# A change to a kernel

A Trainium2 kernel in Tile. Each change is traced through the code before it is run; then its result is given, and at the end why.

## The inputs

From the reference program:

~~~python
D_MODEL = 1024
BATCH = 1
SEQ = 2048
DEPTH = 1
SSM_WIDTH = D_MODEL // 2
SSM_GROUP = 16
SSM_GROUPS = SSM_WIDTH // SSM_GROUP
SSM_STATE = 64
ATTN_HEADS = 8
ATTN_HEAD_DIM = 64
ATTN_WIDTH = ATTN_HEADS * ATTN_HEAD_DIM
Q_BLOCK = 128
LN_EPS = 1e-5
DEEPNORM_ALPHA = (2.0 * DEPTH) ** 0.25
DEEPNORM_BETA = (8.0 * DEPTH) ** -0.25
IN_SPLITS = (SSM_WIDTH, SSM_WIDTH, ATTN_WIDTH, ATTN_WIDTH, ATTN_WIDTH, ATTN_HEADS,
             ATTN_WIDTH, D_MODEL, D_MODEL)
IN_COLS = sum(IN_SPLITS)
kernel_name = "hybrid_s5_fox_gated_deepnorm"
~~~

The reference program's inputs, by name, type and shape:

~~~text
x: float32 [1, 2048, 1024]
c: float32 [1, 1024]
w_ada: float32 [1, 1024, 3072]
b_ada: float32 [1, 3072]
w_in: float32 [1, 1024, 5128]
b_f: float32 [1, 8]
lam_re: float32 [1, 32, 64]
lam_im: float32 [1, 32, 64]
log_dt: float32 [1, 32]
ssm_b_re: float32 [1, 32, 64, 16]
ssm_b_im: float32 [1, 32, 64, 16]
ssm_c_re: float32 [1, 32, 16, 64]
ssm_c_im: float32 [1, 32, 16, 64]
ssm_d: float32 [1, 512]
w_glu: float32 [1, 512, 1024]
w_proj_ssm: float32 [1, 512, 1024]
w_proj_attn: float32 [1, 512, 1024]
w_out: float32 [1, 1024, 1024]
ln_g: float32 [1, 1024]
ln_b: float32 [1, 1024]
~~~

## The kernel

This version passes the check below. Parts that the changes do not touch are left out, as marked.

~~~python
from contextlib import ExitStack
import concourse.bass as bass
import concourse.tile as tile
from concourse import mybir
from concourse._compat import with_exitstack
from concourse.masks import make_identity
F32 = mybir.dt.float32
F32R = mybir.dt.float32r
I32 = mybir.dt.int32
AF = mybir.ActivationFunctionType
ALU = mybir.AluOpType
AX = mybir.AxisListType
PSUM = bass.MemoryType.PSUM
S = 2048
D = 1024
NW = 4
WT = 512
KD = D // 128
# ... lines 19 to 34 left out
class Model:
    LAT = dict(pe=dict(dve=230, act=270, pool=260, pe=0), dve=dict(pe=190, act=150, pool=130, dve=125),
               act=dict(pe=190, dve=198, pool=110, act=0), pool=dict(pe=190, dve=155, act=175, pool=100))
    def lat(self, e, by):
        return self.LAT.get(e, {}).get(by, 70.0)
    def __init__(self):
        self.t = dict(pe=0.0, dve=0.0, act=0.0, pool=0.0, sp=0.0, dma=0.0)
        self.wr, self.ac = {}, {}
        self.slots, self.count = {}, {}
        self.held = []
    def tile(self, pool, shape, dtype, tag=None, bufs=1, name=None):
        if tag is None:
            return pool.tile(shape, dtype, name=name)
        n = self.count.get((id(pool), tag), 0)
        self.count[id(pool), tag] = n + 1
        key = (id(pool), tag, n % bufs)
        old = self.slots.get(key)
        if old is not None:
            self.settle((), (old,))
        t = pool.tile(shape, dtype, tag=tag, bufs=bufs, name=name)
        self.slots[key] = t.tensor.name
        self.ac[t.tensor.name] = {"sp" if e == "in" else e: end for e, end in self.ac.get(old, {}).items()}
        return t
    @staticmethod
    def aps(kw):
        rd, wt = [], []
        for k, v in kw.items():
            if isinstance(v, bass.AP) and v.space != bass.MemoryType.DRAM:
                (wt if k in ("out", "accum_out") else rd).append(v.tensor.name)
        return rd, wt
    def deps(self, e, kw):
        rd, wt = self.aps(kw)
# ... lines 67 to 71 left out
        for n in wt:
            for by, end in self.ac.get(n, {}).items():
                if by not in (e, "in") or (by == "in" and e != "sp"):
                    r = max(r, end + self.lat(e, by))
            if e == "sp":
                r = max(r, self.ac.get(n, {}).get("sp", 0.0) + self.lat(e, e))
        return r
    def cost(self, e, op, kw):
        o = kw.get("out")
        n = 1
        for d in o.shape[1:]:
            n *= d
        if e == "pe":
            if op == "transpose":
                return n * 0.835
            if kw["rhs"].dtype == F32R:
# ... lines 88 to 108 stand in the diff
        c, r = self.cost(e, op, kw), self.deps(e, kw)
        if e == "sp":
            dram = any(isinstance(v, bass.AP) and v.space == bass.MemoryType.DRAM for v in kw.values())
            self.t["sp"] = max(self.t["sp"], r) + (470 if dram else 640)
# ... lines 113 to 116 left out
        rd, wt = self.aps(kw)
# ... lines 118 to 122 left out
    def settle(self, rd, wt, dma=False):
        for h in [h for h in self.held if any(n in h[2] for n in rd)
                  or any(n in h[1] or (not dma and n in h[2]) for n in wt)]:
            if h in self.held:
                self.release(h)
    def release(self, h):
        self.held.remove(h)
# ... lines 130 to 134 left out
    def merge(self, streams):
        live = [[g, 0.0] for g in streams]
        def pump(e):
            try:
                e[1] = next(e[0])
            except StopIteration:
                live.remove(e)
# ... lines 142 to 158 left out
class Engine:
    def __init__(self, model, name, eng):
        self.m, self.name, self.eng = model, name, eng
    def __getattr__(self, op):
        fn = getattr(self.eng, op)
        def call(**kw):
            self.m.settle(*self.m.aps(kw), dma=self.name == "sp")
            self.m.run(self.name, op, kw)
            return fn(kw["out"], 0.0) if op == "memset" else fn(**kw)
        return call
    def when(self, **kw):
        d = self.m.deps(self.name, kw)
        return d if self.name in ("pe", "sp") else max(d, self.m.t[self.name])
    def soon(self, op, /, **kw):
        yield self.when(**kw)
        getattr(self, op)(**kw)
    def later(self, op, /, **kw):
        rd, wt = self.m.aps(kw)
        self.m.settle(rd, wt, dma=True)
        self.m.held.append((self.m.deps(self.name, kw), rd, wt, lambda: getattr(self, op)(**kw)))
@with_exitstack
def hybrid_layer(ctx: ExitStack, tc: tile.TileContext, x, c, w_ada, b_ada, w_in, b_f, lam_re, lam_im,
# ... lines 181 to 184 left out
    T = M.tile
    pe, dve, act, pool, sp = (Engine(M, n, e) for n, e in (
        ("pe", nc.tensor), ("dve", nc.vector), ("act", nc.scalar), ("pool", nc.gpsimd), ("sp", nc.sync)))
    def scratch(name, shape):
        if scr is not None and name in scr:
            return scr[name]
        return nc.dram_tensor(name, shape, F32, kind="Internal").ap()
# ... lines 192 to 206 left out
    def pl(es, name, bufs=1, **kw):
        return es.enter_context(tc.tile_pool(name=name, bufs=bufs, reuse_waits="tile", **kw))
# ... lines 209 to 220 left out
    psp = pl(ctx, "psp", space=PSUM)
# ... lines 222 to 237 left out
    def ps_tile(n=[0]):
        n[0] += 1
        tag, bufs = (("acc", 1) if n[0] % 4 == 0 else ("sc", 3))
        return T(psp, [128, 512], F32, tag=tag, bufs=bufs, name="pp")
    def pt_tile():
        return T(psp, [128, 512], F32, tag="pt", bufs=2, name="pt")
# ... lines 244 to 250 stand in the diff
        return raw
    def split_wide(raw, n):
        hi = T(wpa, [128, KD, 264], F32R, tag="hi", bufs=2, name="hi")
# ... lines 254 to 259 left out
    def rstd_of(p, mv, n):
        vr = T(p, [128, n], F32, tag="vr", bufs=2, name="vr")
        sq = T(p, [128, n], F32, tag="sq", bufs=2, name="sq")
        rs = T(p, [128, n], F32, tag="rs", bufs=2, name="rs")
        yield from dve.soon("tensor_scalar", out=vr, in0=mv[:, :, 1], scalar1=EPS, scalar2=None, op0=ALU.add)
# ... lines 265 to 271 left out
        dve.tensor_scalar(out=sq, in0=sq, scalar1=-0.5, scalar2=1.5, op0=ALU.mult, op1=ALU.add)
# ... lines 273 to 275 left out
        nm = T(p, [128, n], F32, tag="nm", bufs=2, name="nm")
        dve.scalar_tensor_tensor(out=nm, in0=mv[:, :, 0], scalar=-1.0, in1=rs, op0=ALU.mult, op1=ALU.mult)
        return rs, nm
    done = dict(ln=[0] * NW, mods=0, tr=0, lo=0, w=0)
    def until(f):
        return lambda: 0.0 if f() else None
    def modulation():
        cth = adp.tile([128, KD], F32, name="cth")
        act.activation(out=cth, in_=cact, func=AF.Tanh, scale=0.5)
        one = adp.tile([128, 1], F32, name="one")
        act.activation(out=one, in_=ident[:, 0:1], func=AF.Sqrt)
        dve.tensor_scalar(out=cth, in0=cth, scalar1=1.0, scalar2=0.5, op0=ALU.add, op1=ALU.mult)
        dve.tensor_mul(out=cact, in0=cact, in1=cth)
        dve.tensor_scalar(out=bt[:, 8:16], in0=bt[:, 8:16], scalar1=1.0, scalar2=None, op0=ALU.add)
        prs = []
        def products(kt):
            wt = wts[kt]
            pr = T(adp, [128, 2, 256], F32, tag="pr", bufs=2, name="pr")
            for i in range(2):
                yield from act.soon("activation", out=pr[:, i], in_=wt[:, 6 + i], func=AF.Identity,
                                    scale=cact[:, 6 + i:7 + i])
            yield from pool.soon("tensor_add", out=pr[:, 0], in0=pr[:, 0], in1=pr[:, 1])
            prs.append(pr)
        yield until(lambda: units)
        yield from products(0)
        for kt in range(KD):
# ... lines 302 to 305 left out
            for k in range(1, 6):
                dve.scalar_tensor_tensor(out=acc, in0=wt[:, k], scalar=cact[:, k:k + 1], in1=acc, op0=ALU.mult,
                                         op1=ALU.add)
# ... lines 309 to 315 left out
            accs.append((acc, prs.pop(0)[:, 0]))
    accs = []
    def modulation_columns():
        m2 = mods.rearrange("p (a k) -> p a k", k=KD)
        b2 = bt.rearrange("p (a k) -> p a k", k=KD)
        for kt in range(KD):
            yield until(lambda: accs)
            ab = accs.pop(0)
            ps = bg_tile()
# ... lines 325 to 330 left out
            yield from dve.soon("tensor_reduce", out=o, in_=ps[:, 0:256].rearrange("p (a b) -> p a b", b=128),
                                axis=AX.X, op=ALU.add)
            dve.tensor_add(out=o, in0=o, in1=b2[:, 0:2, kt])
            done["mods"] = kt + 1
    def column_sums(acc, n, c0):
        for g in range(n // 512):
# ... lines 337 to 342 left out
            dve.tensor_reduce(out=o, in_=ps.rearrange("p (a b) -> p a b", b=128), axis=AX.X, op=ALU.add)
        e = c0 + n // 128
        dve.tensor_add(out=mods[:, c0:e], in0=mods[:, c0:e], in1=bt[:, c0:e])
    def load_ada(kt):
# ... lines 347 to 351 left out
        wts.append(wt)
    def load_w(kt):
        raw = T(adp, [128, 512], F32, tag="wk", bufs=4, name="wk")
        sp.later("dma_start", out=raw, in_=w_in2[kt * 128:(kt + 1) * 128, C_XS:C_XS + 512])
        wrows.append(raw)
    wts, wrows, xq, lo_q = [], [], [], []
    def load_x(i):
# ... lines 359 to 363 left out
        xq.append(xt)
    def normalized():
        for w in range(NW):
            yield until(lambda: len(xq) >= 4 and done["mods"] >= (0, 7, 8, 8)[w])
            xts = [xq.pop(0) for _ in range(4)]
            mv = T(lnp, [128, 4, 2], F32, tag="mv", bufs=2, name="mv")
            for i in range(4):
                st = T(lnp, [128, 2, 6], F32, tag="bst", bufs=2, name="bst")
                for hf in range(2):
                    yield from dve.soon("bn_stats", out=st[:, hf, :], in_=xts[i][:, hf * 512:(hf + 1) * 512])
                dve.bn_aggr(out=mv[:, i, :], in_=st)
            rs, nm = yield from rstd_of(lnp, mv, 4)
            for i in range(4):
                if w == 0 and i % 2:
                    yield from dve.soon("tensor_scalar", out=xts[i], in0=xts[i], scalar1=rs[:, i:i + 1],
                                        scalar2=nm[:, i:i + 1], op0=ALU.mult, op1=ALU.add)
                    continue
                yield from act.soon("activation", out=xts[i], in_=xts[i], func=AF.Identity, scale=rs[:, i:i + 1],
                                    bias=nm[:, i:i + 1])
            units.append(xts)
    units = []
    def modulated():
        for w in range(NW):
            yield until(lambda: len(units) > w)
            xts = units[w]
            for kt in range(KD):
# ... lines 390 to 395 left out
                if w == 2 and kt == 0:
                    esad.close()
                    utq = pl(esl, "ut23")
                    for w_ in range(2, 4):
                        uh.append([utq.tile([128, WT], F32R, name=f"uh{w_}_{k}") for k in range(KD)])
                        ul.append([utq.tile([128, WT], F32R, name=f"ul{w_}_{k}") for k in range(KD)])
                yield until(lambda: done["lo"] >= 8 * w + kt - 1)
                ut = T(lnp, [128, WT], F32, tag="u", bufs=2, name="u")
                yield from act.soon("activation", out=ut, in_=pt, func=AF.Identity, scale=mods[:, 8 + kt:9 + kt],
                                    bias=mods[:, kt:kt + 1])
                if w == 0:
                    act.activation(out=uh[0][kt], in_=pt, func=AF.Identity, scale=mods[:, 8 + kt:9 + kt],
                                   bias=mods[:, kt:kt + 1])
                lo_q.append((w, kt, ut))
# ... lines 410 to 412 left out
    def low_parts():
        for n in range(32):
            yield until(lambda: lo_q)
            w, kt, ut = lo_q.pop(0)
# ... lines 417 to 421 left out
    def first_weights():
        yield until(lambda: units)
        for kt in range(KD):
            raw = wrows.pop(0)
# ... lines 426 to 434 left out
    def phase_1a():
        wx = [(ws[0], 0), (ws[0], 128), (ws[1], 0), (ws[1], 128)]
        raw, wv = None, []
        for w in range(NW):
            for ms in (((0, 1, 2, 3),) if w < 3 else ((0, 1), (2, 3))):
                pss = {m: ps_tile() for m in ms}
                for kt in range(KD):
                    yield until(lambda: done["ln"][w] > kt and done["w"] > kt)
                    for m in ms:
# ... lines 444 to 449 left out
                        if kt == KD - 1:
                            if m % 2 == 0:
                                st = T(stg, [128, 2, 512], F32, tag="st", bufs=2, name="st")
                            xs = st[:, m % 2].rearrange("p (j c) -> p j c", j=CL)
# ... lines 454 to 461 left out
                if w == 3:
                    if ms[0] == 0:
                        wv.append(split_wide(raw, 256))
                        raw = load_wide(C_V + 256, 264)
                    else:
                        wv.append(split_wide(raw, 264))
                        raw = load_wide(C_K, 256)
        for ch in range(2):
            hi, lo = wv[ch]
            n = 256 + 8 * ch
            for tt in range(16):
                w, o = tt // 4, (tt % 4) * 128
# ... lines 474 to 480 left out
                st = T(stg, [128, 2, 512], F32, tag="st", bufs=2, name="st")[:, 0].rearrange("p (h a d) -> p h a d", h=4, a=2)
                pv = ps[:, 0:256].rearrange("p (h d) -> p h d", d=DH)
                act.activation(out=st[:, :, 0, :].bitcast(F32R), in_=pv, func=AF.Copy)
                dve.tensor_sub(out=st[:, :, 1, :].bitcast(F32R), in0=pv, in1=st[:, :, 0, :])
                sp.later("dma_start", out=v_sc[ch * 4:(ch + 1) * 4, tt * 128:(tt + 1) * 128, :]
                         .rearrange("h t e -> t h e"), in_=st.rearrange("p h a d -> p h (a d)"))
                if ch:
                    dve.tensor_add(out=fz[:, tt, :], in0=ps[:, 256:264], in1=bfb)
            if ch == 0:
                wk.append(split_wide(raw, 256))
# ... lines 491 to 518 left out
    def projections():
# ... lines 520 to 526 left out
        for j, (kind, m, col) in enumerate(jobs):
# ... lines 528 to 533 left out
            for w in range(NW):
# ... lines 535 to 544 left out
                if kind in "qk":
                    sc = 0.125 if kind == "q" else 1.0
                    st = T(stg, [128, 2, 512], F32, tag="st", bufs=2, name="st")
# ... lines 548 to 557 left out
                else:
                    st = T(stg, [128, 2, 512], F32, tag="st", bufs=2, name="st")
# ... lines 560 to 570 left out
    def forget_bias():
        with ExitStack() as es:
# ... lines 573 to 593 left out
            for w in range(NW):
# ... lines 595 to 599 left out
                kw = dict(out=row, data0=one, data1=ps[0:8, :], op0=ALU.mult, op1=ALU.add,
                          initial=0.0 if prev is None else prev[:, 511:512])
# ... lines 602 to 606 left out
    def gate():
        with ExitStack() as es:
            gp = pl(es, "gp", side="right")
            acc = gp.tile([128, D], F32, name="gacc")
            for k in range(KD):
# ... lines 612 to 617 left out
                else:
                    yield from dve.soon("scalar_tensor_tensor", out=acc, in0=wt, scalar=cact[:, k:k + 1], in1=acc,
                                        op0=ALU.mult, op1=ALU.add)
# ... lines 621 to 623 left out
    def ssm_params():
        with ExitStack() as es:
# ... lines 626 to 634 left out
            lr, li = t32(), t32()
            ldt = p.tile([32, 1], F32, name="ldt")
            sp.dma_start(out=lr, in_=lam_re[0])
            sp.dma_start(out=li, in_=lam_im[0])
# ... lines 639 to 641 left out
            act.activation(out=mag, in_=lr, func=AF.Exp, scale=ldt)
            dve.tensor_scalar(out=arg, in0=li, scalar1=ldt, scalar2=None, op0=ALU.mult)
            def rnd(o, i, scale):
                dve.tensor_scalar(out=o, in0=i, scalar1=scale, scalar2=12582912.0, op0=ALU.mult, op1=ALU.add)
                dve.tensor_scalar(out=o, in0=o, scalar1=-12582912.0, scalar2=None, op0=ALU.add)
            qn, r, a, b = t32(), t32(), t32(), t32()
            rnd(qn, arg, 1.0 / PI_2)
            dve.scalar_tensor_tensor(out=r, in0=qn, scalar=-PI_A, in1=arg, op0=ALU.mult, op1=ALU.add)
            dve.scalar_tensor_tensor(out=r, in0=qn, scalar=-PI_B, in1=r, op0=ALU.mult, op1=ALU.add)
            dve.scalar_tensor_tensor(out=r, in0=qn, scalar=-PI_C, in1=r, op0=ALU.mult, op1=ALU.add)
            rnd(a, qn, 0.25)
            dve.scalar_tensor_tensor(out=qn, in0=a, scalar=-4.0, in1=qn, op0=ALU.mult, op1=ALU.add)
# ... lines 654 to 656 left out
            def horner(o, co):
                dve.tensor_scalar(out=o, in0=r2, scalar1=co[0], scalar2=co[1], op0=ALU.mult, op1=ALU.add)
                for k in co[2:]:
                    dve.tensor_mul(out=o, in0=o, in1=r2)
                    dve.tensor_scalar(out=o, in0=o, scalar1=k, scalar2=None, op0=ALU.add)
# ... lines 662 to 669 left out
            dve.tensor_scalar(out=a, in0=a, scalar1=-1.0, scalar2=1.0, op0=ALU.mult, op1=ALU.add)
            dve.tensor_scalar(out=b, in0=b, scalar1=-0.5, scalar2=1.0, op0=ALU.mult, op1=ALU.add)
# ... lines 672 to 687 left out
            lin(den, lr, lr, li, li, False)
            dve.reciprocal(out=den, in_=den)
            dve.tensor_scalar(out=am, in0=pr[1], scalar1=-1.0, scalar2=None, op0=ALU.add)
            lin(cr, am, lr, pi[1], li, False)
            lin(ci, pi[1], lr, am, li, True)
# ... lines 693 to 736 left out
            with ExitStack() as es2:
# ... lines 738 to 747 left out
                for o, m_, x_, op in ((0, bs, bw, ALU.add), (1, bw, bs, ALU.subtract)):
# ... lines 749 to 790 left out
    sq = dict(a=0, b=0, c=0, d=0, e=0, r=0, x=0, t=0, ready=False, st={})
    esss = ExitStack()
    def side():
        yield until(lambda: done.get("wide"))
# ... lines 795 to 810 left out
    def stage_l():
        yield until(lambda: sq["ready"])
        p = sq["p"]
        for g in range(NG):
# ... lines 815 to 820 left out
            sq["st"][g] = dict(pk=pk, xr=xr)
    def stage_a():
        yield until(lambda: sq["ready"])
        p, sign = sq["p"], sq["sign"]
        for g in range(NG):
            yield until(lambda: g in sq["st"] and sq["b"] >= g)
            d = sq["st"][g]
# ... lines 828 to 859 left out
                                              (sn, (sa, cb), (ca, sb), "tensor_add")):
                yield from pool.soon("tensor_mul", out=o, in0=p1, in1=q1)
                yield from pool.soon("tensor_mul", out=ta, in0=p2, in1=q2)
                yield from pool.soon(op, out=o, in0=o, in1=ta)
# ... lines 864 to 872 stand in the diff
            ol = T(p, [128, 128], F32R, tag="ol", bufs=2, name="ol")
            xh = T(p, [128, NCH], F32R, tag="xh", bufs=2, name="xh")
            xl = T(p, [128, NCH], F32R, tag="xl", bufs=2, name="xl")
            yield from act.soon("activation", out=xh, in_=d["xr"], func=AF.Copy)
# ... lines 877 to 885 left out
            act.activation(out=ih, in_=ps[:, 128:256], func=AF.Copy)
            act.activation(out=ohv, in_=so, func=AF.Copy)
            yield dve.when(in_=ps)
            dve.tensor_copy(out=kd, in_=ps[0:16, 0:128])
# ... lines 890 to 895 stand in the diff
            yield from pool.soon("tensor_sub", out=olv, in0=so, in1=f32(ohv))
            d["o"] = (oh, ol)
            yield dve.when(out=k_)
            dve.tensor_copy(out=kh[:, 112:240].bitcast(F32R), in_=kd)
# ... lines 900 to 907 left out
    def stage_t():
        for g in range(NG):
            yield until(lambda: g in sq["st"] and "tx" in sq["st"][g] and sq["d"] >= g - 1)
            p, d = sq["p"], sq["st"][g]
# ... lines 912 to 921 left out
    def swap(o, i):
        yield act.when(out=o, in_=i)
        for a, b in ((0, 64), (64, 0)):
# ... lines 925 to 933 stand in the diff
            sw = T(p, [128, NCH], F32, tag="sw", bufs=1, name="sw")
# ... lines 935 to 940 stand in the diff
            rho = d["pk"][:, 146:147].to_broadcast([128, NCH])
            yield from dve.soon("tensor_tensor_scan", out=gs, data0=rho, data1=m1, initial=0.0,
                                op0=ALU.mult, op1=ALU.add)
# ... lines 944 to 946 left out
    def stage_r():
        for g in range(NG):
            yield until(lambda: g in sq["st"] and "g" in sq["st"][g])
            p, d = sq["p"], sq["st"][g]
# ... lines 951 to 962 left out
            sq["r"] = g + 1
            yield from act.soon("activation", out=sh[:, 1:NCH], in_=m1[:, 0:n], func=AF.Copy)
            yield from dve.soon("tensor_sub", out=sl[:, 1:NCH], in0=m1[:, 0:n], in1=f32(sh[:, 1:NCH]))
# ... lines 966 to 974 stand in the diff
            mm3(Y, d["o"], d["s"], False, True)
            del sq["st"][g]
            sq["d"] = g + 1
            q2 = T(p, [128, NCH], F32, tag="q2", bufs=1, name="q2")
            y2 = T(p, [128, NCH], F32, tag="y2", bufs=2, name="y2")
            yield from act.soon("activation", out=q2, in_=Y, func=AF.Square, scale=0.044715 ** 0.5)
# ... lines 981 to 986 stand in the diff
    rounds = [(h, p_) for h in range(NH) for p_ in range(8)]
    RING = 6
    def load_keys():
# ... lines 990 to 1009 left out
    def pools():
        nonlocal atp, bgp
        yield until(lambda: done.get("ssm"))
# ... lines 1013 to 1019 left out
        yield until(lambda: done.get("proj"))
# ... lines 1021 to 1026 left out
        atp = pl(esat, "atp", side="right")
        done["at"] = done["bg"] = True
    atp = bgp = None
    NCK = 24
    WR = 10
    ck = dict(tiles={}, jobs=0)
    def weight_chunks():
        order = [(w_glu, 4 + i // 2 if i % 2 == 0 else i // 2) for i in range(8)]
        order += [(w_proj_ssm, i) for i in range(8)] + [(w_proj_attn, i) for i in range(8)]
        yield until(lambda: done.get("bg"))
        raws = []
        def load():
            if order:
                src, i = order.pop(0)
                raw = T(bgp, [128, 4, 128], F32, tag="wraw", bufs=2, name="wraw")
                sp.later("dma_start", out=raw, in_=src[0][:, i * 128:(i + 1) * 128].rearrange("(k p) n -> p k n", p=128))
                raws.append(raw)
        load()
        for n in range(NCK):
            yield until(lambda: n < WR or n - WR in ck["free"])
            load()
            raw = raws.pop(0)
# ... lines 1049 to 1053 left out
            ck["tiles"][n] = (hi, lo)
    ck["free"] = set()
    def mm4(ps, n, bh, bl, o=slice(None)):
        hi, lo = ck["tiles"][n]
# ... lines 1058 to 1065 left out
    def inputs():
        yield until(lambda: done.get("bg"))
# ... lines 1068 to 1070 left out
        def load():
            kind, w, kt = order.pop(0)
# ... lines 1073 to 1080 left out
            raws.append((kind, w, kt, rv))
        def there():
            kind, w, kt = order[0]
            return kind == "y" or (kind == "h" and w < done.get("glu", 0)) or (kind == "o" and w < done.get("oz", 0))
        while order or raws:
# ... lines 1086 to 1090 left out
            kind, w, kt, rv = raws.pop(0)
# ... lines 1092 to 1094 left out
            yield until(lambda: done.get("used", 0) >= len(act_in) - 2)
# ... lines 1096 to 1106 left out
            hs.append(hi)
            lq.append(lo)
    sides, side_q = [], []
    def load_side():
        kind, w, m = sides.pop(0)
# ... lines 1112 to 1120 left out
        side_q.append(zt)
    def next_side():
        while sides and live["zt"] < 3 and len(side_q) < 2:
            if sides[0][0] == "o" and (done.get("used", 0) < 8 or stop < 3):
                break
            load_side()
        return side_q.pop(0)
    posts = []
    live = dict(bg=0, zt=0)
    def finish():
        while not done.get("posts"):
            yield until(lambda: posts or done.get("posts"))
            if posts:
                yield from posts.pop(0)
    def background():
# ... lines 1136 to 1138 left out
        def gated(w, m, pa, pb, zt):
            th = T(bgp, [128, 512], F32, tag="th", bufs=2, name="th")
            yield from act.soon("activation", out=th, in_=pb, func=AF.Tanh, scale=0.25)
            yield from dve.soon("scalar_tensor_tensor", out=th, in0=th, scalar=1.0, in1=pa, op0=ALU.add, op1=ALU.mult)
            live["bg"] -= 2
# ... lines 1144 to 1149 left out
        def ssm_part(w, m, ps, zt):
            yield from dve.soon("scalar_tensor_tensor", out=zt, in0=zt, scalar=1.0, in1=ps, op0=ALU.add, op1=ALU.mult)
            live["bg"] -= 1
            live["zt"] -= 1
            sp.later("dma_start", out=ms_sc[m * 128:(m + 1) * 128, w * WT:(w + 1) * WT], in_=zt)
        def merged(u, ps, zt):
# ... lines 1156 to 1158 left out
            yield from dve.soon("scalar_tensor_tensor", out=gt, in0=gt, scalar=1.0, in1=ps[:, 0:256], op0=ALU.add,
                                op1=ALU.mult)
            live["bg"] -= 1
# ... lines 1162 to 1165 left out
            mg[u].append((mh, ml))
        for w in range(NW):
            yield until(lambda: ("y", w) in act_in)
            bh, bl = act_in["y", w]
            for m in range(4):
                yield until(lambda: live["bg"] == 0 and (side_q or live["zt"] < 3))
                zt = next_side()
                live["bg"] += 2
                pb, pa = bg_tile(), bg_tile()
                yield until(lambda: 2 * m + 1 in ck["tiles"])
# ... lines 1176 to 1179 left out
                posts.append(gated(w, m, pa, pb, zt))
            done["used"] = done.get("used", 0) + 1
        for w in range(NW):
            yield until(lambda: ("h", w) in act_in)
            bh, bl = act_in["h", w]
            for m in range(8):
                yield until(lambda: live["bg"] < 2 and (side_q or live["zt"] < 3))
                zt = next_side()
                live["bg"] += 1
                ps = bg_tile()
                yield until(lambda: 8 + m in ck["tiles"])
                yield from mm4(ps, 8 + m, bh, bl)
                if w == NW - 1:
                    ck["free"].add(8 + m)
                posts.append(ssm_part(w, m, ps, zt))
            done["used"] += 1
        for u in range(8 if stop >= 3 else 0):
# ... lines 1197 to 1201 left out
            for m in range(8):
                yield until(lambda: live["bg"] < 4 and (side_q or live["zt"] < 3)
                            and 8 * u + m - MR < done.get("mused", 0))
                zt = next_side()
                live["bg"] += 1
                ps = bg_tile(m)
                yield until(lambda: 16 + m in ck["tiles"])
                yield from mm4(ps[:, 0:256], 16 + m, bh, bl, o)
                posts.append(merged(u, ps, zt))
            if u % 2:
                done["used"] += 1
        yield until(lambda: live["bg"] == 0)
# ... lines 1214 to 1219 left out
    exps = []
    def scores():
        fds = {}
        yield until(lambda: done.get("at"))
# ... lines 1224 to 1226 left out
        def diag(r):
            h, p_ = rounds[r]
            fd = T(atp, [128, 2, 128], F32, tag="fd", bufs=3, name="fd")
# ... lines 1230 to 1233 left out
        for r, (h, p_) in enumerate(rounds):
            yield until(lambda: done.get("tt", 0) >= r - 2)
# ... lines 1236 to 1238 left out
            if at["n"] < 4 * NH and at["n"] <= 4 * h + p_ // 2 + 2 and (at["n"] - RING) // 4 < (done.get("tt", 0)) // 8:
# ... lines 1240 to 1242 left out
                diag(r)
            qd = at["q"].pop(r)
            srow = T(atp, [128, 2, S], F32, tag="srow", bufs=3, name="srow")
# ... lines 1246 to 1253 stand in the diff
                i = 2 * p_ + qb
                slot = 0
                for b in range(nb):
                    n = min(512, keys - 512 * b)
                    if n == 512 and qb == 0 and b == nb - 1:
                        n = 384
                    ks, fb = at["k"][h, b], at["f"][h, b]
                    ps = T(psp, [128, 512], F32, tag="sc", bufs=3, name="sc")
                    yield pe.when(out=ps, a=qd, b=ks)
                    for a in range(2):
                        pe.matmul(out=ps[:, 0:n], lhsT=qd[:, a, qb * 128:(qb + 1) * 128], rhs=ks[:, 0:n],
                                  start=(a == 0), stop=(a == 1))
                    off = min(512, 128 * i - 512 * b)
                    for c0, c1, bias in ((0, off, fb[:, 0:max(off, 1)]), (off, off + 128, fds[r][:, qb, :])):
                        if c1 > c0 and c1 <= 512:
                            dve.tensor_tensor_reduce(out=srow[:, qb, 512 * b + c0:512 * b + c1], in0=ps[:, c0:c1],
                                                     in1=bias, scale=1.0, scalar=-3.0e38, op0=ALU.subtract,
# ... lines 1271 to 1277 stand in the diff
    def keys_wait(r):
        if (at["n"] - RING) // 4 < done.get("tt", 0) // 8 or at["n"] < RING:
            load_keys()
        return rounds[r][0] * 4 + rounds[r][1] // 2 < at["n"]
    def exponentials():
        while True:
# ... lines 1284 to 1296 stand in the diff
                    dve.tensor_reduce(out=li[:, :, 0], in_=ls[:, :, 0:j + 1], axis=AX.X, op=ALU.add)
                    dve.reciprocal(out=li[:, :, 0], in_=li[:, :, 0])
                else:
                    dve.reciprocal(out=li[:, :, 0], in_=ls[:, :, 0])
                dve.tensor_scalar(out=lb, in0=li.to_broadcast([128, 2, 64]), scalar1=4.0, scalar2=None, op0=ALU.mult)
    def weights_times_v():
# ... lines 1303 to 1308 stand in the diff
            pend, t, acc, first = [], 0, None, True
            pt = None
            while t < nt or pend:
                rt = rp = None
                if t < nt and len(pend) < 3:
                    if pt is None:
                        pt = pt_tile()
                    rt = pe.when(out=pt, in_=srow)
                if pend:
                    if acc is None:
                        acc = T(psp, [128, 512], F32, tag="acc", bufs=1, name="acc")
                    rp = pe.when(out=acc, a=pend[0][1], b=pend[0][2], c=lb)
                r_ = min(v for v in (rt, rp) if v is not None)
                yield r_
                if rp is None or (rt is not None and rt <= rp):
                    last = t == nt - 1
                    ph = T(atp, [128, 512], F32R, tag="ph", bufs=3, name="ph")
                    plo = T(atp, [128, 512], F32R, tag="pl", bufs=3, name="pl")
                    for kt in range(2):
                        for qb in range(2):
                            if last and kt > qb:
                                continue
                            o, c0 = (2 * t + kt) * 128, ((kt ^ last) * 2 + qb) * 128
                            pe.transpose(out=pt[:, c0:c0 + 128], in_=srow[:, qb, o:o + 128], identity=ident)
# ... lines 1333 to 1338 left out
                    pend.append((t, ph, plo))
# ... lines 1340 to 1343 left out
                else:
                    t_, ph, plo = pend.pop(0)
                    if first:
                        for qb in range(2):
                            pe.transpose(out=acc[0:64, 256 + qb * 128:256 + (qb + 1) * 128], in_=lb[:, qb, :],
# ... lines 1349 to 1356 left out
            done["tt"] = r + 1
            o = T(atp, [64, 512], F32, tag="oo", bufs=2, name="oo")
            ol = T(atp, [64, 256], F32, tag="ot", bufs=2, name="ot")
            act.activation(out=o, in_=acc[0:64, :], func=AF.Copy)
            act.activation(out=ol, in_=acc[64:128, 0:256], func=AF.Copy)
            fins.append((r, o, ol, za))
        yield until(lambda: done.get("fins", 0) == len(rounds))
# ... lines 1364 to 1366 left out
    fins = []
    def normalize():
        while done.get("fins", 0) < len(rounds):
            yield until(lambda: fins)
            r, o, ol, za = fins.pop(0)
# ... lines 1372 to 1380 left out
            done["fins"] = r + 1
    def output():
        yield until(lambda: done.get("at", 0) is None)
# ... lines 1384 to 1388 left out
        def load(k):
# ... lines 1390 to 1392 left out
            raws.append(raw)
# ... lines 1394 to 1406 left out
        for k in range(KD):
            raw = raws.pop(0)
# ... lines 1409 to 1413 left out
                load(k + 3)
        gtb, lgb, lbb = rows
        done["rows"] = lgb, lbb
# ... lines 1417 to 1422 stand in the diff
                o = slice(i * 128, (i + 1) * 128)
                for hf in range(2):
                    cs = slice(hf * 512, (hf + 1) * 512)
                    ps = ps_tile()
                    for kt in range(KD):
# ... lines 1428 to 1433 left out
                        if i and hf:
                            done["mused"] = done.get("mused", 0) + 1
                    dve.tensor_mul(out=rt[:, cs], in0=ps, in1=gtb[:, cs])
                    dve.scalar_tensor_tensor(out=rt[:, cs], in0=xt[:, cs], scalar=ALPHA, in1=rt[:, cs],
                                             op0=ALU.mult, op1=ALU.add)
                    tails.append((t0, rt, cs))
    tails = []
    ctx_r = ExitStack()
    def tail():
        for n in range(16):
            yield until(lambda: tails)
            fin = done["fin"]
            st = T(fin, [128, 2, 6], F32, tag="st3", bufs=2, name="st3")
            mv = T(fin, [128, 1, 2], F32, tag="mv3", bufs=2, name="mv3")
            for hf in range(2):
                yield until(lambda: tails)
                t0, rt, cs = tails.pop(0)
                yield from dve.soon("bn_stats", out=st[:, hf, :], in_=rt[:, cs])
            dve.bn_aggr(out=mv[:, 0, :], in_=st)
            rs, _ = yield from rstd_of(fin, mv, 1)
            lgb, lbb = done["rows"]
            for hf in range(2):
                c = slice(hf * 512, (hf + 1) * 512)
                yield from dve.soon("scalar_tensor_tensor", out=rt[:, c], in0=rt[:, c], scalar=mv[:, 0, 0:1],
                                    in1=lgb[:, c], op0=ALU.subtract, op1=ALU.mult)
# ... lines 1459 to 1464 stand in the diff
    if stop >= 3:
        streams += [finish(), tail()]
    if stop >= 2:
# ... lines 1468 to 1476 left out
def kernel(**inputs):
# ... lines 1478 to 1484 left out
    for name in _INS:
        a = _np.ascontiguousarray(inputs[name])
        arrays[f"in_{name}_dram"] = a
        args.append(nc.dram_tensor(f"in_{name}_dram", a.shape, _mybir.dt.from_np(a.dtype), kind="ExternalInput").ap())
    for i, (shape, dtype) in enumerate(_OUTS):
        dt = _mybir.dt.from_np(_np.dtype(dtype))
        args.append(nc.dram_tensor(f"out_{i}_dram", shape, dt, kind="ExternalOutput").ap())
# ... lines 1492 to 1495 left out
~~~

## The check

Each version is built for the chip and then run in the instruction-level simulator with its race detector on. The run must end, and the outputs must be finite and agree with the reference within bounds. A version can fail by a data race, a semaphore race, a deadlock, NaN or inf, wrong values, a read of memory that it has not written, or a refusal by the build. The simulator fills memory that was never written with NaN and refuses most reads of bytes that still belong to an earlier tile. Tile gives a tile its slot at its first write; tiles of one tag take their slots in the order in which the code first writes them, while other ready work may be reordered; a deadlock over slots is found when the kernel is built. The race detector takes semaphore waits and drains, with what follows from them, as order. Queue order serves between TensorE's matmuls and transposes, except in the row-tile case below; on another engine it does not order a compute instruction's write after an earlier compute instruction's read, whatever the distance. It also counts as data races, when nothing orders them, two engines on one PSUM bank and 32-partition quadrant, reads included; two matmuls from different row tiles of one tiling mode into one bank and quadrant; and two Pool instructions in which different Q7 cores both read or both write the same 16 partitions, the cores being counted from each operand's start partition. A wait on an engine's compute instruction covers its earlier compute instructions. Most reads of SBUF or PSUM bytes last written under another tensor's name are refused, padding included.

## Change 1, to the kernel above

~~~diff
--- before.py
+++ after.py
@@ -88,21 +88,25 @@
                 return max(n, 2) * (0.4167 if n >= 256 else 1.667)
             return max(n * 1.667, 60.0)
         if e == "dve":
-            if op == "bn_stats":
-                n = 512
+            if op in ("bn_stats", "tensor_reduce"):
+                n = 1
+                for d in kw["in_"].shape[1:]:
+                    n *= d
             if op == "reciprocal":
                 return 70 + 6.3 * n
-            ins = [v for k, v in kw.items() if isinstance(v, bass.AP)]
+            ins = [v for v in kw.values() if isinstance(v, bass.AP)]
+            c = 60 * sum(isinstance(kw.get(k), bass.AP) for k in ("scalar", "scalar1", "scalar2", "initial"))
             if op in ("tensor_copy", "tensor_scalar") and all(v.space != PSUM for v in ins):
-                return 70 + 0.52 * n
-            return 68 + 1.042 * n
+                return c + 70 + 0.52 * n
+            return c + 68 + 1.042 * n
         if e == "act":
             c = (60 if kw["in_"].space == PSUM else 95) + 0.833 * n
-            return c + 90 * any(isinstance(kw.get(k), bass.AP) for k in ("scale", "bias", "accum_out"))
+            return c + 178 * isinstance(kw.get("scale"), bass.AP) + 90 * ("accum_out" in kw)
         if e == "pool":
             if op == "memset":
                 return 20 + n
-            return 160 + 0.835 * n if op == "tensor_scalar" else 130 + 2.14 * n
+            c = 160 + 0.835 * n if op == "tensor_scalar" else 130 + 2.14 * n
+            return c + 0.5 * n * (o.dtype == F32R and abs(o.ap[-1][0]) != 1)
         by = n * o.shape[0] * 4
         return by / 360.0
     def run(self, e, op, kw):
@@ -244,7 +248,15 @@
     def bg_tile(n=None):
         if n is not None and n % 4 > 1:
             return pt_tile()
-        return T(psp, [128, 512], F32, tag="bg", bufs=2, name="bg")
+        bg["n"] += 1
+        return T(psp, [128, 512], F32, tag=f"bg{bg['n'] % 2}", bufs=1, name="bg")
+    bg = dict(n=0, used=set())
+    def bank():
+        i = next(i for i in (0, 1) if i not in bg["used"])
+        bg["used"].add(i)
+        return i, T(psp, [128, 512], F32, tag=f"bg{i}", bufs=1, name="bg")
+    def bank_free():
+        return len(bg["used"]) < 2
     def load_wide(col, n):
         raw = T(wpa, [128, KD, 264], F32, tag="raw", bufs=1, name="raw")
         sp.later("dma_start", out=raw[:, :, 0:n], in_=w_in2[:, col:col + n].rearrange("(k p) n -> p k n", p=128))
@@ -864,9 +876,9 @@
             d["tables"] = True
     def stage_b():
         for g in range(NG):
-            yield until(lambda: sq["a"] > g and sq["d"] >= g - 1)
+            yield until(lambda: sq["a"] > g and sq["d"] >= g - 1 and bank_free())
             p, d = sq["p"], sq["st"][g]
-            ps = bg_tile()
+            b, ps = bank()
             ih = T(p, [128, 128], F32R, tag="ih", bufs=2, name="ih")
             il = T(p, [128, 128], F32R, tag="il", bufs=2, name="il")
             oh = T(p, [128, 128], F32R, tag="oh", bufs=2, name="oh")
@@ -890,6 +902,7 @@
             dve.scalar_tensor_tensor(out=kd[:, 0:16], in0=ident[0:16, 0:16], scalar=sq["dsk"][:, g:g + 1],
                                      in1=kd[:, 0:16], op0=ALU.mult, op1=ALU.add)
             yield from dve.soon("tensor_sub", out=il, in0=ps[:, 128:256], in1=f32(ih))
+            bg["used"].remove(b)
             yield from pool.soon("tensor_sub", out=xl, in0=d["xr"], in1=f32(xh))
             sq["x"] = g + 1
             d["i"], d["x"] = (ih, il), (xh, xl)
@@ -925,9 +938,10 @@
             act.activation(out=o[a:a + 64, :], in_=i[b:b + 64, :], func=AF.Copy)
     def stage_c():
         for g in range(NG):
-            yield until(lambda: g in sq["st"] and "x" in sq["st"][g] and "tables" in sq["st"][g])
+            yield until(lambda: g in sq["st"] and "x" in sq["st"][g] and "tables" in sq["st"][g]
+                        and bank_free())
             p, d = sq["p"], sq["st"][g]
-            ps = bg_tile()
+            b, ps = bank()
             U = ps[:, 0:NCH]
             yield pe.when(out=ps, a=d["i"][1], b=d["x"][1])
             mm3(U, d["i"], d["x"], True, True)
@@ -935,6 +949,7 @@
             m1 = T(p, [128, NCH], F32, tag="m1", bufs=1, name="m1")
             yield from swap(sw, U)
             yield from dve.soon("tensor_mul", out=m1, in0=U, in1=d["cs"])
+            bg["used"].remove(b)
             yield from pool.soon("tensor_mul", out=sw, in0=sw, in1=d["sn"])
             pool.tensor_add(out=m1, in0=m1, in1=sw)
             gs = T(p, [128, NCH], F32, tag="gs", bufs=2, name="gs")
@@ -966,9 +981,10 @@
             d["s"] = (sh, sl)
     def stage_d():
         for g in range(NG):
-            yield until(lambda: g in sq["st"] and "s" in sq["st"][g] and "t" in sq["st"][g])
+            yield until(lambda: g in sq["st"] and "s" in sq["st"][g] and "t" in sq["st"][g]
+                        and bank_free())
             p, d = sq["p"], sq["st"][g]
-            ps = bg_tile()
+            b, ps = bank()
             Y = ps[:, 0:NCH]
             yield pe.when(out=ps, a=d["t"][0], b=d["s"][1])
             mm3(Y, d["t"], d["x"], True, False)
@@ -981,6 +997,7 @@
             yield from dve.soon("scalar_tensor_tensor", out=q2, in0=q2, scalar=1.0, in1=Y, op0=ALU.add, op1=ALU.mult)
             yield from act.soon("activation", out=q2, in_=q2, func=AF.Tanh, scale=0.7978845608028654)
             yield from dve.soon("scalar_tensor_tensor", out=y2, in0=q2, scalar=1.0, in1=Y, op0=ALU.add, op1=ALU.mult)
+            bg["used"].remove(b)
             sp.later("dma_start", out=y_sc[g * GH:(g + 1) * GH].rearrange("h t c -> (h t) c"), in_=y2)
             sq["e"] = g + 1
     at = dict(k={}, v={}, f={}, n=0, q={}, qr=0)
@@ -1246,8 +1263,6 @@
             mx = T(atp, [128, 2, 5], F32, tag="mx", bufs=3, name="mx")
             nm = T(atp, [128, 2], F32, tag="nm", bufs=3, name="nm")
             ls = T(atp, [128, 2, 4], F32, tag="ls", bufs=3, name="ls")
-            li = T(atp, [128, 2, 1], F32, tag="li", bufs=3, name="li")
-            lb = T(atp, [128, 2, 64], F32, tag="lb", bufs=2, name="lb")
             keys = 256 * (p_ + 1)
             nb = (keys + 511) // 512
             for qb in range(2):
@@ -1271,7 +1286,7 @@
                                                      op1=ALU.max, accum_out=mx[:, qb, slot:slot + 1])
                             slot += 1
                 dve.tensor_reduce(out=nm[:, qb:qb + 1], in_=mx[:, qb, 0:slot], axis=AX.X, op=ALU.max, negate=True)
-                exps.append((r, qb, i, srow, nm, ls, li, lb))
+                exps.append((r, qb, i, srow, nm, ls))
                 if qb == 0 and r + 1 < len(rounds) and (rounds[r + 1][0], rounds[r + 1][1] // 2) in at["f"]:
                     diag(r + 1)
             done["qk"] = r + 1
@@ -1284,13 +1299,16 @@
             yield lambda: 0.0 if exps or done.get("qk", 0) == len(rounds) else None
             if not exps:
                 return
-            r, qb, i, srow, nm, ls, li, lb = exps.pop(0)
+            r, qb, i, srow, nm, ls = exps.pop(0)
             n = 128 * (i + 1)
             for j, c0 in enumerate(range(0, n, EC)):
                 v = srow[:, qb, c0:min(n, c0 + EC)]
                 yield from act.soon("activation", out=v, in_=v, func=AF.Exp, bias=nm[:, qb:qb + 1],
                                     accum_out=ls[:, qb, j:j + 1])
             if qb:
+                yield until(lambda: done.get("tt", 0) >= r - 1)
+                li = T(atp, [128, 2, 1], F32, tag="li", bufs=2, name="li")
+                lb = T(atp, [128, 2, 64], F32, tag="lb", bufs=2, name="lb")
                 box[r] = (srow, lb)
                 yield dve.when(in_=ls)
                 if j:
@@ -1303,6 +1321,7 @@
         for r, (h, p_) in enumerate(rounds):
             yield until(lambda: r in box)
             srow, lb = box.pop(r)
+            yield until(lambda: done.get("fins", 0) >= r - 1)
             za = T(atp, [64, 256], F32, tag="za", bufs=2, name="za")
             sp.later("dma_start", out=za, in_=za_sc[h * 64:(h + 1) * 64, p_ * 256:(p_ + 1) * 256])
             nt = p_ + 1
@@ -1417,6 +1436,7 @@
         for u in range(8):
             for i in range(2):
                 t0 = u * 256 + i * 128
+                yield until(lambda: done.get("tails", 0) >= 2 * u + i - 1)
                 xt = T(fin, [128, D], F32, tag="xt", bufs=1, name="xt3")
                 rt = T(fin, [128, D], F32, tag="rt", bufs=2, name="rt3")
                 sp.later("dma_start", out=xt, in_=x2[t0:t0 + 128, :])
@@ -1459,6 +1479,7 @@
                 yield from dve.soon("scalar_tensor_tensor", out=rt[:, c], in0=rt[:, c], scalar=rs, in1=lbb[:, c],
                                     op0=ALU.mult, op1=ALU.add)
                 sp.later("dma_start", out=out[0, t0:t0 + 128, c], in_=rt[:, c])
+            done["tails"] = n + 1
     streams = [side(), stage_d(), stage_r(), stage_c(), stage_t(), stage_b(), stage_a(), stage_l(), pools()]
     if stop >= 2:
         streams += [exponentials(), weights_times_v(), normalize(), scores()]
~~~

### Trace

1. Hunks in order.
- `cost`: DVE takes n from `in_` for `bn_stats` and `tensor_reduce`, and adds 60 per AP scalar. ACT and Pool prices change, with a new read of `o.ap[-1][0]`.
- `bg_tile`: tag `bg` with two buffers becomes tags `bg0` and `bg1` with one each. New `bg`, `bank()`, `bank_free()`.
- `stage_b`, `stage_c`, `stage_d`: take a PSUM bank with `bank()`, wait on `bank_free()`, give it back with `bg["used"].remove(b)`.
- `scores`: no longer makes `li`, `lb`; the `exps` tuple has six items.
- `exponentials`: makes `li` (3 buffers become 2) and `lb` (2) after a wait on `done["tt"]`.
- `weights_times_v`: waits on `done["fins"] >= r - 1` before `za`.
- `output`: waits on `done["tails"] >= 2 * u + i - 1`; `tail` sets `done["tails"]`.

2. Can the new cost code raise an error? `kw["in_"]` is read for `bn_stats` and `tensor_reduce`; every printed call of either passes `in_=` (`in_=xts[i][...]`, `in_=ps[:, 0:256].rearrange(...)`, `in_=ps.rearrange(...)`, `in_=mx[:, qb, 0:slot]`, `in_=ls[:, :, 0:j + 1]`, `in_=rt[:, cs]`). `kw.get(k)` handles a missing scalar. On Pool, `memset` returns earlier, and `o.ap` is read only where `o.dtype == F32R`, as for `xl` and `olv`. Tiles count as `bass.AP` in `aps`, and an AP carries `ap` as a list of [step, count] pairs, so `o.ap[-1][0]` is an integer. The arithmetic multiplies booleans, which is legal. The model only moves the order in which instructions are emitted, held DMAs included.

3. PSUM space. `acc` 1, `sc` 3, `pt` 2, `bg` 2 made 8 banks of 2 KiB. Now `bg0` 1 and `bg1` 1 replace `bg` 2: still 8. The Trainium skill's page on PSUM gives 8 banks per partition, so the pool just fits, as long as no omitted line still asks for tag `bg`. All printed `bg` requests go through `bg_tile` or `bank`.

4. `bank()` by hand. With `used` = {}, `stage_b` for g=0 gets 0 and makes a `bg0` tile; used={0}. A stage that takes a bank while 0 is held gets 1. A third stage sees `len(bg["used"]) < 2` false and waits. Can `next(...)` run empty? The test and the call must not be separated by another stream's step; after the resume from `until(...)` only plain assignments run before `bank()`, and no yield lies between. Whether `merge` re-evaluates the lambda at the moment of resuming is in lines 142 to 158, which are left out; a condition such as `len(xq) >= 4` before `xq.pop(0)` (sole consumer) is no direct proof of it. A stale test would raise StopIteration inside a generator, a build error. It stays a residual risk.

5. Is the bank given back after its last reader is emitted?
- `stage_b`: readers of `ps` are `ih` (ACT), `kd` (DVE) and `il` (DVE); the remove follows `il`. After it, `xl` reads `d["xr"]`, and `olv` reads `so` on Pool, which cannot touch PSUM, so `so` is not in this bank. Lines 900 to 907 are unseen.
- `stage_c`: `swap(sw, U)` on ACT, then `m1 = U * cs` on DVE; the remove follows. Later lines do not read `ps` or `U`.
- `stage_d`: Y is read by `q2` (ACT), `q2` (DVE) and `y2` (DVE); the remove follows `y2`.

Two engines reading one bank is the PSUM collision that the Trainium skill's PSUM page describes, reads included. Those pairs are on one tensor name, and Tile serialises same-bank pairs within a tensor, so no change there.

6. Does `b` survive until the remove? In `stage_c` and `stage_d` no printed line rebinds it; `swap` has its own `a, b`. In `stage_b` lines 877 to 885 are unseen; a rebinding there would raise KeyError. Nothing printed does so.

7. Can stages hold banks while waiting on one another? After `bank()`, the printed yields up to the remove are `soon` and `when`, which are times and not conditions, so a holder always proceeds. Say `stage_b` at g=1 and `stage_c` at g=0 hold both banks: each finishes on its own, then `stage_d` takes one. No circular wait among the three.

8. `bg_tile` ignores `used`. Who calls it while stages hold a bank? `modulation_columns` runs in the earliest phase. `background` waits for ("y", w) in `act_in`, filled by `inputs`, which waits for `done.get("bg")`, set by `pools` after `done.get("ssm")`. Where "ssm" is set is left out; its name suggests a place after the stages. Even where an extra `bg_tile` met a held bank, its first write would wait for readers that sit on ACT and DVE and need no later TensorE work, so a cycle is not shown.

9. `background` on alternating tags. In the first loop `live["bg"] == 0` precedes two calls: one of each tag, both read before `live["bg"] -= 2`. In the second loop `live["bg"] < 2`: with one live, `finish` handles posts in order, so the older is gone, and alternation lands on its tag. In the third, m=0,1 take bg, 2,3 take pt, 4,5 bg; at `live["bg"] < 4` the oldest of the last four is freed, so m=4 meets the tag of m=0. This is the same rotation as `n % bufs` gave, since nothing else uses those tags by then.

10. `li`/`lb` lifetimes. r=0 and r=1: `tt >= -1` and `>= 0` hold at once. r=2 needs tt>=1, so round 0's `lb` reads are emitted before slot 0 is retaken. r=63 needs 62, so round 61 is over. `li` is read only by `exponentials` itself. The lambda captures `r`, unchanged during the pause; `j` keeps its last value.

11. Does that wait close a cycle? Exponentials at r waits for `weights_times_v` to finish r-2, whose `box` entry was set earlier. That one waits for fins >= r-3, so `normalize` of r-4, already queued. `scores` at r waits tt >= r-2, weaker than r-1. `srow`, `nm` and `ls` with 3 buffers are retaken at r+3, only after tt >= r+1. Progress exists at each trip.

12. Can `lb` be read before its write is emitted? `box[r]` is set, then a yield on `dve.when(in_=ls)`, then the writes. `weights_times_v` reads `lb` only in its second branch, after `pend` holds (ph, plo). The split needs `pt` out of PSUM; `plo` is a difference involving a PSUM operand, which Pool cannot read, so it would go through DVE and end after the time held by the yield. Lines 1333 to 1338 are unseen. The printed sequence does not expose an early read.

13. `fins` wait. r=2 needs fins>=1, so round 0 is normalised before `za`, `oo` and `ot` slots 0 are retaken. `normalize` only needs entries appended before. At the end `done["fins"] == len(rounds)` is reached as before.

14. `tails` wait. Index n=2u+i: n=0,1 pass; n=2 needs tails>=1, so `rt` slot 0 has been scaled and its stores queued; n=15 needs 14. `tail` for n-2 consumes two entries that `output` appended during n-2, and `done["rows"]` is set before the loop. The held `sp.later` stores are settled by `T` on the old slot. No cycle.

15. Weighing. No printed access loses its order, no value changes, and the new waits all ask for work already queued. The riskiest new access is the first write into a `bank()` tile over a previous holder's reads; it closes with `bg["used"].remove(b)` after the last reader and Tile's own release wait. What remains is a slot deadlock from the reshuffled emission order, or an unseen `bg_tile` user during the stages. The forecast is a pass.

Verdict before the run: it passes the check (chance of passing: 80 in 100).

### Result

The version passed the check.

## Why change 1 passed

A near version deadlocked:

~~~text
DeadlockException: Deadlock detected!
Tile bg_4976 (needed by I-5030, InstMatmult from kernel.py::171) is waiting for a slot of tag 'bg' (without tag= or offset=, a tile's tag is its name) of pool 'psp' (bufs=2); all of that tag's slots are held by bg_4917, bg_4936.
If the tiles on a line above must be live at the same time, raise bufs= for their tag or give some of them another tag.
  line 1498, in kernel: with _tile.TileContext(nc) as tc:
~~~

From that version to this one (the hunks that bear on the fault; 2 others are left out):

~~~diff
--- before.py
+++ after.py
@@ -249,5 +249,13 @@
         if n is not None and n % 4 > 1:
             return pt_tile()
-        return T(psp, [128, 512], F32, tag="bg", bufs=2, name="bg")
+        bg["n"] += 1
+        return T(psp, [128, 512], F32, tag=f"bg{bg['n'] % 2}", bufs=1, name="bg")
+    bg = dict(n=0, used=set())
+    def bank():
+        i = next(i for i in (0, 1) if i not in bg["used"])
+        bg["used"].add(i)
+        return i, T(psp, [128, 512], F32, tag=f"bg{i}", bufs=1, name="bg")
+    def bank_free():
+        return len(bg["used"]) < 2
     def load_wide(col, n):
         raw = T(wpa, [128, KD, 264], F32, tag="raw", bufs=1, name="raw")
@@ -869,7 +877,7 @@
     def stage_b():
         for g in range(NG):
-            yield until(lambda: sq["a"] > g and sq["d"] >= g - 1)
+            yield until(lambda: sq["a"] > g and sq["d"] >= g - 1 and bank_free())
             p, d = sq["p"], sq["st"][g]
-            ps = bg_tile()
+            b, ps = bank()
             ih = T(p, [128, 128], F32R, tag="ih", bufs=2, name="ih")
             il = T(p, [128, 128], F32R, tag="il", bufs=2, name="il")
@@ -895,4 +903,5 @@
                                      in1=kd[:, 0:16], op0=ALU.mult, op1=ALU.add)
             yield from dve.soon("tensor_sub", out=il, in0=ps[:, 128:256], in1=f32(ih))
+            bg["used"].remove(b)
             yield from pool.soon("tensor_sub", out=xl, in0=d["xr"], in1=f32(xh))
             sq["x"] = g + 1
@@ -930,7 +939,8 @@
     def stage_c():
         for g in range(NG):
-            yield until(lambda: g in sq["st"] and "x" in sq["st"][g] and "tables" in sq["st"][g])
+            yield until(lambda: g in sq["st"] and "x" in sq["st"][g] and "tables" in sq["st"][g]
+                        and bank_free())
             p, d = sq["p"], sq["st"][g]
-            ps = bg_tile()
+            b, ps = bank()
             U = ps[:, 0:NCH]
             yield pe.when(out=ps, a=d["i"][1], b=d["x"][1])
@@ -940,4 +950,5 @@
             yield from swap(sw, U)
             yield from dve.soon("tensor_mul", out=m1, in0=U, in1=d["cs"])
+            bg["used"].remove(b)
             yield from pool.soon("tensor_mul", out=sw, in0=sw, in1=d["sn"])
             pool.tensor_add(out=m1, in0=m1, in1=sw)
@@ -971,7 +982,8 @@
     def stage_d():
         for g in range(NG):
-            yield until(lambda: g in sq["st"] and "s" in sq["st"][g] and "t" in sq["st"][g])
+            yield until(lambda: g in sq["st"] and "s" in sq["st"][g] and "t" in sq["st"][g]
+                        and bank_free())
             p, d = sq["p"], sq["st"][g]
-            ps = bg_tile()
+            b, ps = bank()
             Y = ps[:, 0:NCH]
             yield pe.when(out=ps, a=d["t"][0], b=d["s"][1])
@@ -986,4 +998,5 @@
             yield from act.soon("activation", out=q2, in_=q2, func=AF.Tanh, scale=0.7978845608028654)
             yield from dve.soon("scalar_tensor_tensor", out=y2, in0=q2, scalar=1.0, in1=Y, op0=ALU.add, op1=ALU.mult)
+            bg["used"].remove(b)
             sp.later("dma_start", out=y_sc[g * GH:(g + 1) * GH].rearrange("h t c -> (h t) c"), in_=y2)
             sq["e"] = g + 1
~~~

The weakest place is PSUM tag rotation among `stage_b`, `stage_c` and `stage_d`. All three draw on two banks and are interleaved by modelled time, so a third tile's first write can be emitted before the last reads of the two tiles before it.

The near version has that shape: one tag `bg` with `bufs=2`, and no condition that counts holders. Its message says `bg_4976`, needed by matmul I-5030, waits while `bg_4917` and `bg_4936` hold both slots. Likely the holders' remaining readers stood behind work that needed I-5030; the message names neither those readers nor the stages.

In this version a stage resumes only when `bank_free()` is true, takes an index not in `bg["used"]`, and runs `bg["used"].remove(b)` only after its last printed read: `il`, `m1` or `y2`. The next holder's tile therefore comes after those reads in program order. One tag per bank makes it wait for the freed bank.

The rule, from the message and the check: a slot is taken at first write and must first be released, and Tile finds the cycle while building. The starting kernel also had `bufs=2` without the guard; likely its emission order under the older cost figures protected it. That link was not run separately.

On a chip. No chip run of this version is shown, and a pass in the simulator leaves that open.

The trace in hindsight. The forecast was right. Steps 5 and 7 decided it: each bank is returned after its last printed reader, and a holder's printed yields are times, not conditions. Step 8's ground for its extra case, that the readers of a held bank need no later TensorE work, is not sound: the near version deadlocked on a first write that waited for two held slots. The counts hold: 1 + 3 + 2 + 2 = 8 banks; round 2 needs `tt` of 1, round 63 needs 62; tile 15 needs `tails` of 14. Step 9 does not cover the passage from the second `background` loop to the third, where `live["bg"] < 4` alone would admit a third `bg` tile; left-out lines stand there. Steps 4, 6, 8 and 12 also lean on left-out lines. The pass settles, for this build, the doubts about `next(...)` running empty, a rebound `b`, and a slot deadlock.

To carry over. When interleaved generators share PSUM slots and a change can alter their emission order, check that each acquisition is conditioned on a free slot and that the release is recorded only after the last reader of the old tile has been emitted.
